# A change to a kernel

A Trainium2 kernel in Tile. Each change is traced through the code before it is run; then its result is given, and at the end why.

## The inputs

From the reference program:

~~~python
D_MODEL = 1024
BATCH = 1
SEQ = 2048
DEPTH = 1
DEC_BATCH = 8
DEC_SEQ = 16
PAST_LEN = 1024
CHUNK = 64
A_HEADS = 8
A_HEAD_DIM = 64
A_WIDTH = A_HEADS * A_HEAD_DIM
A_BAND_CHUNKS = 8
A_WINDOW = A_BAND_CHUNKS * CHUNK
A_BAND = A_WINDOW + CHUNK
MAX_REL = 256
B_HEADS = 4
B_HEAD_DIM = 64
B_WIDTH = B_HEADS * B_HEAD_DIM
CONV_W = 4
C_WIDTH = D_MODEL - A_WIDTH - B_WIDTH
C_GROUP = 16
C_GROUPS = C_WIDTH // C_GROUP
C_STATE = 64
D_FF = 4 * D_MODEL
IN_SIZES = (A_WIDTH, A_WIDTH, A_WIDTH, 3 * B_WIDTH, B_HEADS, B_HEADS, B_WIDTH, C_WIDTH)
IN_WIDTH = 3 * A_WIDTH + 4 * B_WIDTH + 2 * B_HEADS + C_WIDTH
DN_ALPHA = (2.0 * DEPTH) ** 0.25
DN_BETA = (8.0 * DEPTH) ** -0.25
LN_EPS = 1e-5
RMS_EPS = 1e-6
NEG_INF = -1e30
kernel_name = 'hymba_streaming_encoder_step'
_first_inputs = setup_inputs
_narrow_inputs = setup_inputs
~~~

## The kernel

This version passes the check below. Parts that the changes do not touch are left out, as marked.

~~~python
import math
from contextlib import ExitStack
import numpy as np
import concourse.bass as bass
import concourse.tile as tile
from concourse import mybir
F32 = mybir.dt.float32
F32R = mybir.dt.float32r
BF16 = mybir.dt.bfloat16
I32 = mybir.dt.int32
AF = mybir.ActivationFunctionType
OP = mybir.AluOpType
AX = mybir.AxisListType
PSUM = bass.MemoryType.PSUM
DM = 1024
# ... lines 16 to 19 left out
PARTS = ((0, 768, ((0, 384), (384, 384))),
# ... lines 21 to 24 left out
HPITCH = 8 * (16 * 128 + 16)
NDIAG = 4
# ... lines 27 to 31 left out
class K:
    def __init__(self, nc, tc, A):
        self.nc, self.tc, self.A = nc, tc, A
        self.es = ExitStack()
    def pool(self, name, bufs, space=None, es=None, side=None):
        kw = {"space": space} if space is not None else {}
        if side:
            kw["side"] = side
        if space != bass.MemoryType.DRAM:
            kw["reuse_waits"] = "tile"
        return (es or self.es).enter_context(self.tc.tile_pool(name=name, bufs=bufs, **kw))
    def split(self, hi, lo, src):
        nc = self.nc
        nc.scalar.copy(hi, src)
        nc.vector.tensor_tensor(lo, src, hi.bitcast(F32), OP.subtract)
    def mm3(self, out, lh, ll, rh, rl, first, last):
        mm = self.nc.tensor.matmul
        mm(out, lh, rh, start=first, stop=False)
        mm(out, lh, rl, start=False, stop=False)
        mm(out, ll, rh, start=False, stop=last)
    def ld(self, pool, name):
        t = pool.tile(list(self.A[name].shape), F32, name="ld_" + name)
        self.nc.sync.dma_start(t, self.A[name])
        return t
    def run(self, upto=99):
        nc, A = self.nc, self.A
        with self.es:
            self.cst = self.pool("cst", 1)
            self.dram = self.pool("dram", 1, bass.MemoryType.DRAM)
            d = self.dram
            def parts(name, rows):
                return [d.tile([rows, T], F32, name=f"{name}{j}") for j, (_, T, _) in enumerate(PARTS)]
            self.bT = parts("bT", 768)
            TA = (512, 512, 512, 640)
            self.qT, self.kT = ([d.tile([512, T], F32, name=f"{n}{j}") for j, T in enumerate(TA)]
                                for n in ("qT", "kT"))
            self.gT = parts("gT", 256)
            self.vS = [d.tile([T, 512], F32, name=f"vS{j}") for j, T in enumerate(TA)]
            self.baS = [d.tile([T, 8], F32, name=f"baS{j}") for j, (_, T, _) in enumerate(PARTS)]
            self.aD = d.tile([NDIAG, 4 * HPITCH], F32, name="aD")
            self.gD = d.tile([NTILE, 4, 128], F32, name="gD")
            self.tD = d.tile([2, NDIAG, 4 * HPITCH], F32, name="tD")
# ... lines 74 to 78 left out
            self.x1 = d.tile([NT, DM], F32, name="x1")
            self.ident = self.ld(self.cst, "c_ident")
# ... lines 81 to 96 left out
    def merge(self, *streams):
        now = [[0.0, i, g, p] for i, (g, p) in enumerate(streams)]
        while now:
            s = min(now)
            try:
                s[0] += next(s[2]) * s[3]
            except StopIteration:
                now.remove(s)
    def mix(self, upto):
        nc, A = self.nc, self.A
        bes, ses = ExitStack(), ExitStack()
        self.bp = self.pool("bp", 3, PSUM, es=bes, side="right")
        self.brp = self.pool("brp", 1, PSUM, es=bes, side="right")
        self.pp = self.pool("pp", 2, PSUM, es=ses)
        self.s5p = self.pool("s5p", 2, PSUM, es=ses)
# ... lines 112 to 120 stand in the diff
            self.b_pools(bes)
            for i in range(12):
                next(dense)
                if i % 6 == 5:
                    self.parts_done += 1
                for _ in range(PACE1):
# ... lines 127 to 133 stand in the diff
        nc.sync.dma_start(A["o_v"], self.vS[3])
        ses.close()
        bes.close()
    def deltanet(self):
        gates = -1
        def ready(t):
            return self.parts_done > min(t // 6, 2)
        for t in [0, 2, 4, 6, 8, 10, 16, 12, 14]:
# ... lines 142 to 147 left out
            blk = self.bw.tile([32 * n, 16, 16], F32, name="blk", tag="blk", bufs=2)
# ... lines 149 to 153 left out
            for x, (T, U) in zip(st, TU()):
                self.b_solve(x, T, U)
                o = self.bw.tile([128, 1, 4, 64], F32, name="o", tag="o", bufs=2)
# ... lines 157 to 163 left out
    def evac(self, dst, src, scale=None):
        self.nc.scalar.activation(dst, src, AF.Copy, scale=scale or 1.0)
# ... lines 166 to 181 left out
    def load_x(self, t0, groups):
        x = {}
        for z, (n0, n) in enumerate(groups):
# ... lines 185 to 192 left out
    def feat(self, idx, x, groups, out, by_group=False, w=None):
# ... lines 194 to 197 left out
        for m, z in todo:
            n = groups[z][1]
            ms = slice(m * 128, (m + 1) * 128)
# ... lines 201 to 204 left out
    def to_rows(self, dst, r0, c0, groups, scale=None):
        def out(m, z, ps):
# ... lines 207 to 209 left out
            self.nc.sync.dma_start(dst[r0 + m * 128:r0 + (m + 1) * 128, c0 + n0:c0 + n0 + n], st)
        return out
    def tok(self, src, nw, x, groups, out):
        w = self.weights(src, nw)
        for t in range(sum(n for _, n in groups) // 128):
            z, o = divmod(t, groups[0][1] // 128)
            ts = slice(o * 128, o * 128 + 128)
# ... lines 217 to 223 left out
    def project1(self, es):
# ... lines 225 to 228 left out
        for j, (t0, T, groups) in enumerate(PARTS):
            w = self.weights(A["w_inA"][0])
            x = self.load_x(t0, groups)
            def keep_u(m, z, ps):
# ... lines 233 to 235 left out
                nc.scalar.copy(up[m][:, 0:8, c0:c0 + n // 16], v[:, 7::-1])
# ... lines 237 to 269 left out
    def at(self, parts, t, rows=None):
        j, i = divmod(t, 6)
        return parts[j], slice(i * 128, i * 128 + 128)
    def at_a(self, parts, t):
        j = min(t // 4, 3)
        return parts[j], slice((t - 4 * j) * 128, (t - 4 * j) * 128 + 128)
    def rsqrt(self, pool, x, n, tag):
        V = self.nc.vector
# ... lines 278 to 286 left out
        for _ in range(3):
            V.tensor_tensor(s, cur, cur, OP.mult)
            V.tensor_tensor(s, s, xh, OP.mult)
            V.scalar_tensor_tensor(z, s, 1.5, cur, OP.add, OP.mult)
            cur = z
# ... lines 292 to 297 stand in the diff
        nc, A = self.nc, self.A
        V = nc.vector
        c = self.bc = self.pool("bc", 1, es=es, side="right")
# ... lines 301 to 307 stand in the diff
        self.ones = c.tile([128, 128], F32, name="ones")
        V.memset(self.ones, 1.0)
# ... lines 310 to 315 stand in the diff
            nc.gpsimd.memset(zb, 0.0)
            for t in range(NDIAG):
                for u in range(2):
                    nc.sync.dma_start(self.heads_ap(self.tD[u, t]), zb.rearrange("p (h i) -> p h i", h=4))
        def t4(name, *more):
# ... lines 321 to 327 left out
    def b_pools(self, es):
        self.bw = self.pool("bw", 1, es=es, side="right")
        self.bk = self.pool("bk", 3, es=es, side="right")
    def b_gates(self, j):
        nc = self.nc
        V, mm = nc.vector, nc.tensor.matmul
        t0, T, _ = PARTS[j]
        t0, n = t0 // 128, T // 128
        bw = self.bw
        sl = slice(t0, t0 + n)
        sh = [128, n, 4]
        ba = bw.tile([128, n, 8], F32, name="ba", tag="ba")
# ... lines 340 to 344 left out
        x, y, w = (bw.tile(sh, F32, name="bg" + q, tag="bg" + q) for q in "xyw")
        V.tensor_tensor(x, ba[:, :, 4:8], self.dtb.unsqueeze(1).to_broadcast(sh), OP.add)
# ... lines 347 to 351 left out
        V.tensor_scalar(w, w, 1.0, 1e-30, OP.subtract, OP.add)
# ... lines 353 to 356 left out
        V.tensor_tensor(g, g, self.nea.unsqueeze(1).to_broadcast(sh), OP.mult)
        ps = self.bp.tile([128, 512], F32, name="bps", tag="b", bufs=2)
# ... lines 359 to 363 left out
        mm(ps[:, 0:m], self.tri, gf[:, 0:m], start=True, stop=True)
        mm(ps[:, 128:128 + m], self.blk, gf[:, 0:m], start=True, stop=True)
        if j == 2:
            mm(ps[:, m:m + 4], self.tri16, gf[:, m:m + 4], start=True, stop=True)
            mm(ps[:, 128 + m:132 + m], self.blk16, gf[:, m:m + 4], start=True, stop=True)
        V.tensor_copy(fl(self.gc), ps[:, 0:4 * n])
        nc.scalar.activation(fl(self.egc), ps[:, 0:4 * n], AF.Exp)
        V.tensor_tensor(fl(self.kd), ps[:, 128:128 + 4 * n], fl(self.gc), OP.subtract)
# ... lines 372 to 374 left out
        gt = bw.tile([4 * n, 128], F32, name="gct", tag="gct")
        nc.scalar.activation(gt, pt[0:4 * n, 0:128], AF.Copy, scale=-1.0)
        nc.sync.dma_start(self.gD[sl].rearrange("t h i -> (t h) i"), gt)
        gs = bw.tile([128, m, 2], F32, name="gs", tag="gs")
        V.tensor_tensor(gs, gf[:, 0:m].unsqueeze(2).to_broadcast([128, m, 2]),
                        self.sel.unsqueeze(1).to_broadcast([128, m, 2]), OP.mult)
        ps = self.bp.tile([128, 512], F32, name="bps", tag="b", bufs=2)
        mm(ps[:, 0:2 * m], self.ones, gs.rearrange("p m c -> p (m c)"), start=True, stop=True)
        nc.scalar.activation(self.egt[:, t0:t0 + np_].rearrange("p t h c -> p (t h c)"), ps[:, 0:2 * m], AF.Exp)
        if j == 2:
            g16 = bw.tile([128, 4, 8], F32, name="g16", tag="g16")
            V.tensor_tensor(g16, self.g[:, 16].unsqueeze(2).to_broadcast([128, 4, 8]),
                            self.sel16.unsqueeze(1).to_broadcast([128, 4, 8]), OP.mult)
# ... lines 388 to 394 stand in the diff
        n = 1
        sam = t0 == 16
        bw, bk, bp = self.bw, self.bk, self.bp
        T = n * 128
# ... lines 399 to 401 left out
        s2 = bw.tile([128, 6, T], F32, name="s2", tag="s2")
        cv = bw.tile([128, 6, 8 if sam else 1, 3], F32, name="cv", tag="cv")
        for f in range(6):
            fr = slice(f * 128, (f + 1) * 128)
            if sam:
                cin = bw.tile([128, 8, 19], F32, name="cins", tag="cin", bufs=3)
# ... lines 408 to 412 left out
            else:
                cin = bw.tile([128, T + 3], F32, name="cin", tag="cin", bufs=3)
# ... lines 415 to 429 left out
            th = bw.tile([128, T], F32, name="th", tag="th", bufs=2)
            nc.scalar.activation(th, s2[:, f], AF.Tanh, scale=0.5)
            V.scalar_tensor_tensor(s2[:, f], th, 1.0, s2[:, f], OP.add, OP.mult)
        if sam:
# ... lines 434 to 436 left out
        qk = bw.tile([128, n, 8, 64], F32, name="qk", tag="qk", bufs=2)
        ss = bw.tile([128, n * 8], F32, name="ss", tag="ss", bufs=2)
        R = []
        for i in range(n):
            t = t0 + i
            ts = slice(i * 128, (i + 1) * 128)
# ... lines 443 to 445 left out
            nc.scalar.copy(qk[:, i], ps.rearrange("p (h d) -> p h d", h=8))
            sq = self.t2("sq").rearrange("p a (b d) -> p (a b) d", d=64)
# ... lines 448 to 452 left out
            r = bk.tile([128, 4, 128], F32, name="R", tag="R")
            V.tensor_tensor(r[:, :, 0:64], ps[:, 0:256].rearrange("p (h d) -> p h d", h=4),
                            self.hbeta[:, t].unsqueeze(2).to_broadcast([128, 4, 64]), OP.mult)
            R.append(r)
        V.tensor_scalar(ss, ss, 4e-6, None, OP.add)
        rn = self.rsqrt(bw, ss, n * 8, "bn").rearrange("p (t h) -> p t h", h=8)
        F = bw.tile([128, n, 6, 4], F32, name="F", tag="F", bufs=2)
        tt = slice(t0, t0 + n)
# ... lines 461 to 466 left out
        st = []
        for i in range(n):
            t = t0 + i
            def fb(j, m):
# ... lines 471 to 484 stand in the diff
            nc.gpsimd.tensor_tensor(as8(qdkb), qk[:, i], fb(2, 8), OP.mult)
            nc.gpsimd.tensor_tensor(R[i][:, :, 64:128], qk[:, i, 4:8], fb(4, 4), OP.mult)
            kd = bk.tile([128, 4, 64], F32, name="kdec", tag="kdec")
            V.tensor_tensor(kd, qk[:, i, 4:8], fb(5, 4), OP.mult)
            qknT = self.t2("qknT")
            qdT = bk.tile([128, 2, 128], F32, name="qdT", tag="qdT")
            kbT = bw.tile([128, 2, 128], F32, name="kbT", tag="kbT", bufs=2)
# ... lines 492 to 494 left out
            nc.scalar.copy(qknT, ps.rearrange("p (f t) -> p f t", f=4))
            ps = bp.tile([128, 512], F32, name="bps", tag="b", bufs=2)
            for f in range(4):
                nc.tensor.transpose(ps[:, f * 128:(f + 1) * 128], qdkb[:, f], self.ident)
# ... lines 499 to 519 stand in the diff
        nc = self.nc
        V = nc.vector
        bw = self.bw
        P = len(st) * 32
        Ti = bw.tile([P, 2, 16, 16], F32, name="Ti", tag="Ti", bufs=1)
        tp = bw.tile([P, 256], F32, name="tp", tag="tp")
        V.tensor_copy(Ti[:, 0], self.id16[:P])
        for j in range(15):
# ... lines 528 to 530 left out
            V.tensor_tensor(pr, blk[:, j, j + 1:16].unsqueeze(2).to_broadcast(sh),
                            Ti[:, 0, j:j + 1, 0:j + 1].to_broadcast(sh), OP.mult)
            V.tensor_tensor(Ti[:, 0, j + 1:16, 0:j + 1], Ti[:, 0, j + 1:16, 0:j + 1], pr, OP.subtract)
        V.tensor_copy(Ti[:, 1], Ti[:, 0].rearrange("p i j -> p j i"))
        def load():
            for i, s in enumerate(st):
                k = s["t"] % NDIAG
                TU = bw.tile([128, 2, 4, 128], F32, name="TU", tag="TU", bufs=3)
                for u in range(2):
                    nc.sync.dma_start(self.diag_ap(self.tD[u, k]), Ti[i * 32:(i + 1) * 32, u])
                    nc.sync.dma_start(TU[:, u], self.heads_ap(self.tD[u, k]))
                yield TU[:, 0], TU[:, 1]
        return load
    def b_solve(self, s, T, U):
        nc = self.nc
# ... lines 546 to 563 stand in the diff
        ws = bw.tile([128, 4, 64], F32, name="wsb", tag="wsb", bufs=2)
        V.tensor_copy(ws, px[:, :, 64:128])
        ps = bp.tile([128, 512], F32, name="bqs", tag="q", bufs=1)
        for p in range(2):
            nc.tensor.transpose(ps[:, p * 128:(p + 1) * 128],
                                ws[:, 2 * p:2 * p + 2].rearrange("p a d -> p (a d)"), self.ident)
        nc.scalar.copy(wT, ps[:, 0:256].rearrange("p (a t) -> p a t", a=2))
        s["X"], s["wT"] = R, wT
    def b_rec(self, st, o):
        nc = self.nc
        V, mm = nc.vector, nc.tensor.matmul
        S = self.S
        for i, s in enumerate(st):
            t, X, wT, qdT, qkT, kd = (s[k] for k in ("t", "X", "wT", "qdT", "qkT", "kd"))
            vn = self.bw.tile([128, 4, 64], F32, name="vn", tag="vn", bufs=2)
            for c in range(2):
                r = slice(c * 64, c * 64 + 64)
                ps = self.brp.tile([128, 512], F32, name="brs", tag="r")
                for p in range(2):
                    mm(ps[r, p * 128:(p + 1) * 128], wT[:, p, r], S[:, p], start=True, stop=True)
                V.tensor_tensor(vn[r], X[r, :, 0:64], ps[r, 0:256].rearrange("p (h e) -> p h e", h=4), OP.subtract)
                ps = self.brp.tile([128, 512], F32, name="brs", tag="r")
# ... lines 586 to 592 stand in the diff
                       vn[r, 2 * p:2 * p + 2].rearrange("p a d -> p (a d)"), start=True, stop=True)
                for h in range(4):
                    q = slice((h % 2) * 64, (h % 2) * 64 + 64)
                    V.scalar_tensor_tensor(S[q, h // 2, q], S[q, h // 2, q], self.egt[q, t, h, c:c + 1],
                                           ps[q, 256 + (h // 2) * 128 + q.start:256 + (h // 2) * 128 + q.stop],
                                           OP.mult, OP.add)
                nc.scalar.copy(o[r, i], ps[r, 0:256].rearrange("p (h e) -> p h e", h=4))
    def b_rec_sample(self, s, o):
        nc, A = self.nc, self.A
        V, mm = nc.vector, nc.tensor.matmul
        p_ = self.bw
        X, wT, qdT, qkT, kd = (s[k] for k in ("X", "wT", "qdT", "qkT", "kd"))
        def t4k(name):
            return p_.tile([128, 2, 4, 128], F32, name=name, tag="TU", bufs=3).rearrange("p a b c -> p (a b) c")
# ... lines 607 to 612 stand in the diff
                nc.gpsimd.memset(Sb, 0.0)
                nc.gpsimd.memset(xm, 0.0)
                for q in range(2):
                    r = slice(q * 64, q * 64 + 64)
                    V.tensor_copy(Sb[r, :, r], Sc[r, p])
                for b in range(8):
                    nc.gpsimd.tensor_copy(xm[:, b, b * 16:b * 16 + 16], src[:, p, b * 16:b * 16 + 16])
                for b in range(8):
# ... lines 621 to 627 stand in the diff
        V.tensor_tensor(vn, X[:, :, 0:64], ps[:, 0:256].rearrange("p (h e) -> p h e", h=4), OP.subtract)
        ps = self.brp.tile([128, 512], F32, name="brs", tag="r")
        through(ps, qdT, False)
        nc.scalar.copy(o[:, 0], ps[:, 0:256].rearrange("p (h e) -> p h e", h=4))
        for p in range(2):
            ps = self.brp.tile([128, 512], F32, name="brs", tag="r")
            for q in range(2):
                h = 2 * p + q
                r = slice(q * 64, q * 64 + 64)
                vm = self.t2("vm").rearrange("p a b -> p (a b)").rearrange("p (b e) -> p b e", b=8)
                V.tensor_tensor(vm, vn[:, h:h + 1].to_broadcast([128, 8, 64]),
                                self.sel16.unsqueeze(2).to_broadcast([128, 8, 64]), OP.mult)
                mm(ps[r], kd[:, h], vm.rearrange("p b e -> p (b e)"), start=True, stop=True)
                V.tensor_tensor(Sc[r, p], Sc[r, p], self.egt16[r, h].unsqueeze(2).to_broadcast([64, 8, 64]), OP.mult)
                V.tensor_tensor(Sc[r, p], Sc[r, p], ps[r].rearrange("p (b e) -> p b e", b=8), OP.add)
        nc.sync.dma_start(A["o_ss"], Sc)
    def b_out(self, t0, n, o):
        nc = self.nc
        V = nc.vector
        bw, bp = self.bw, self.bp
        T = n * 128
        of = o.rearrange("p t h e -> p (t h) e")
        sq = bw.tile([128, n * 4, 64], F32, name="osq", tag="po", bufs=4)
        nc.gpsimd.tensor_tensor(sq, of, of, OP.mult)
        ms = bw.tile([128, n * 4], F32, name="ms", tag="ms", bufs=2)
        V.tensor_reduce(ms, sq, AX.X, OP.add)
        V.tensor_scalar(ms, ms, 1.0 / 64, 1e-6, OP.mult, OP.add)
        rn = self.rsqrt(bw, ms, n * 4, "on")
        V.tensor_tensor(sq, of, rn.unsqueeze(2).to_broadcast([128, n * 4, 64]), OP.mult)
        g = bw.tile([128, 2, T], F32, name="gt", tag="po", bufs=4)
        gsrc, gs = self.at(self.gT, t0)
        gs = slice(gs.start, gs.start + T)
        nc.sync.dma_start(g, gsrc[:, gs].rearrange("(f p) t -> p f t", p=128))
        th = bw.tile([128, 2, T], F32, name="gth", tag="po", bufs=4)
        nc.scalar.activation(th, g, AF.Tanh, scale=0.5)
        V.scalar_tensor_tensor(g, th, 1.0, g, OP.add, OP.mult)
        ps = self.brp.tile([128, 512], F32, name="brs", tag="r")
# ... lines 665 to 670 left out
    def s5_setup(self):
        nc = self.nc
        V = nc.vector
        c = self.s5c
        tes = ExitStack()
        tp = self.pool("s5t", 1, es=tes, side="right")
        are, aim, ldt = self.ld(tp, "s5_are"), self.ld(tp, "s5_aim"), self.ld(tp, "s5_ldt")
        x1b, x2b = self.ld(tp, "s5_x1b"), self.ld(tp, "s5_x2b")
        self.x1c, self.x2c = self.ld(c, "s5_x1c"), self.ld(c, "s5_x2c")
        self.dI, self.h0 = self.ld(c, "s5_dI"), self.ld(c, "s5_h0")
        sg = self.ld(c, "c_sgn")
# ... lines 682 to 691 left out
        V.tensor_scalar(kk, kk, BIG, None, OP.subtract)
        c1 = 6.28125
        c2 = math.floor((2 * math.pi - c1) * 2 ** 21) / 2 ** 21
        c3 = float(np.float32(2 * math.pi - c1 - c2))
# ... lines 696 to 703 left out
        cs, sn = t16("cs"), t16("sn")
        V.tensor_tensor(cs, s, s, OP.mult)
        V.tensor_scalar(cs, cs, -2.0, 1.0, OP.mult, OP.add)
# ... lines 707 to 711 left out
        V.tensor_tensor(pr[:, 1], mag, cs, OP.mult)
# ... lines 713 to 719 left out
        V.tensor_scalar(l1, lr, 1.0, None, OP.subtract)
# ... lines 721 to 726 left out
        V.tensor_tensor(n1, n1, n2, OP.subtract)
# ... lines 728 to 733 left out
        crb = cr.unsqueeze(2).to_broadcast(S3)
        cib = cis.unsqueeze(2).to_broadcast(S3)
# ... lines 736 to 740 left out
        V.tensor_tensor(self.st2, self.st2, t1, OP.subtract)
        m1, m2 = tp.tile([128, 8, 16], F32, name="s5m1"), tp.tile([128, 8, 16], F32, name="s5m2")
        def cmul(dr, di, ar, ai, br, bi, n):
            if n > 1:
                br, bi = br.to_broadcast([128, n, 16]), bi.to_broadcast([128, n, 16])
            V.tensor_tensor(m1[:, :n], ar, br, OP.mult)
            V.tensor_tensor(m2[:, :n], ai, bi, OP.mult)
            V.tensor_tensor(dr, m1[:, :n], m2[:, :n], OP.subtract)
# ... lines 749 to 764 left out
        t2 = tp.tile([128, 16, 64], F32, name="s5tw")
        q1, q2 = t16("q1"), t16("q2")
        for l in range(11):
            n = 1 << max(l - 4, 0)
            V.tensor_tensor(q1, cs, cs, OP.mult)
            V.tensor_tensor(q2, sn, sn, OP.mult)
            if l >= 4:
                V.tensor_tensor(q1, q1, q2, OP.add)
                V.tensor_scalar(q1, q1, -0.5, 1.5, OP.mult, OP.add)
                V.tensor_tensor(cs, cs, q1, OP.mult)
                V.tensor_tensor(sn, sn, q1, OP.mult)
                o, t = slice(n, 2 * n), t2[:, :, 0:n]
                cb, sb = (x.unsqueeze(2).to_broadcast([128, 16, n]) for x in (cs, sn))
                V.tensor_tensor(Tc[:, :, o], Tc[:, :, 0:n], cb, OP.mult)
                V.tensor_tensor(t, Ts[:, :, 0:n], sb, OP.mult)
                V.tensor_tensor(Tc[:, :, o], Tc[:, :, o], t, OP.subtract)
# ... lines 781 to 783 left out
                V.tensor_tensor(q1, cs, cs, OP.mult)
                V.tensor_tensor(q2, sn, sn, OP.mult)
            V.scalar_tensor_tensor(sn, sn, 2.0, cs, OP.mult, OP.mult)
            V.tensor_tensor(cs, q1, q2, OP.subtract)
# ... lines 788 to 792 left out
        hs, h1 = self.ld(tp, "s5_h0s"), tp.tile([128, 16, 8], F32, name="s5h1")
        hf = self.hfin[:, :, 1:9]
        V.tensor_tensor(hf, self.h0, pr[:, 16].unsqueeze(2).to_broadcast([128, 16, 8]), OP.mult)
        V.tensor_tensor(h1, hs, self.pis[:, 16].unsqueeze(2).to_broadcast([128, 16, 8]), OP.mult)
        V.tensor_tensor(hf, hf, h1, OP.add)
        tes.close()
    def s5_psum(self):
        return self.s5p.tile([128, 512], F32, name="s5p", tag="sp")
    def s5(self):
        nc, A = self.nc, self.A
# ... lines 803 to 809 stand in the diff
        zt = s5m.tile([128, 2, 112], F32, name="zt")
        nc.gpsimd.memset(zt, 0.0)
        nc.sync.dma_start(self.kS.rearrange("(a g) h z -> (g h) a z", a=2)[:, :, 0:112], zt)
        for gb in range(16 // G):
            gs = slice(gb * G, gb * G + G)
# ... lines 815 to 820 left out
            for o in range(G):
                g = slice(gb * G + o, gb * G + o + 1)
                sh, sw = [128, 17, 16], [128, 16, 16]
                V.tensor_tensor(ZC[:, o], self.x1c[:, g].to_broadcast(sh), self.prs[:, :, g].to_broadcast(sh), OP.mult)
                nc.gpsimd.tensor_tensor(tz[:, o], self.x2c[:, g].to_broadcast(sh), self.pi[:, :, g].to_broadcast(sh),
                                        OP.mult)
                V.tensor_tensor(WB[:, o], self.st1[:, g].to_broadcast(sw), self.pr[:, 0:16, g].to_broadcast(sw),
                                OP.mult)
                nc.gpsimd.tensor_tensor(tw[:, o], self.st2[:, g].to_broadcast(sw),
                                        self.pis[:, 0:16, g].to_broadcast(sw), OP.mult)
            V.tensor_tensor(ZC, ZC, tz, OP.subtract)
# ... lines 832 to 838 left out
            nc.scalar.copy(WBt, ps.rearrange("p (g a b) -> p g a b", g=G, a=2))
            Kt = s5d.tile([16, G, 16, 16], F32, name="Kt", tag="Kt", bufs=1)
            ps = psum()
            for o in range(G):
                mm(ps[:16, o * 256:(o + 1) * 256], self.st1[:, gb * G + o],
                   ZC[:, o, 0:16].rearrange("p j h -> p (j h)"), start=True, stop=True)
            nc.scalar.copy(Kt, ps[:16].rearrange("p (a j h) -> p a j h", a=G, j=16))
# ... lines 846 to 848 left out
            for o in range(G):
                k = self.kS[gb * G + o]
                nc.sync.dma_start(Tm[:, o], bass.AP(tensor=k.tensor, offset=k.offset,
                                                    ap=[[16, 8], [KPITCH, 16], [1, 256]]))
            ps = psum()
            for o in range(G):
                for hf in range(2):
                    mm(ps[:, o * NC5:(o + 1) * NC5], WBt[:, o, hf], U[:, o, hf], start=hf == 0, stop=hf == 1)
            pv = ps[:, :G * NC5].rearrange("p (a c) -> p a c", a=G)
            V.tensor_tensor(self.hfin[:, gs, 1:9], self.hfin[:, gs, 1:9], pv[:, :, 128:136], OP.add)
            X, Z, B = (s5d.tile([128, G, 128], F32, name=n, tag=n, bufs=1) for n in ("sX", "sZ", "sB"))
# ... lines 860 to 865 left out
            lo, up = slice(0, 64), slice(64, 128)
            V.tensor_tensor(X, pv[:, :, 0:128], Tc, OP.mult)
            V.tensor_tensor(B[lo], pv[up, :, 0:128], Ts[up], OP.mult)
            V.tensor_tensor(B[up], pv[lo, :, 0:128], Ts[lo], OP.mult)
            V.tensor_tensor(X, X, B, OP.subtract)
            for o in range(G):
                g = gb * G + o
                V.tensor_tensor_scan(Z[:, o], self.rho[:, g:g + 1].to_broadcast([128, 128]), X[:, o], 0.0,
# ... lines 874 to 881 left out
            for hf in range(2):
                ps = psum()
                for o in range(G):
                    out = ps[:, o * NC5:(o + 1) * NC5]
                    mm(out, Tm[:, o, hf * 128:(hf + 1) * 128], U[:, o, 0], start=True, stop=False)
                    if hf:
                        mm(out, Tm[:, o, 0:128], U[:, o, 1], start=False, stop=False)
                    mm(out, ZC[:, o, 1 + hf * 8:9 + hf * 8].rearrange("p j h -> p (j h)"), HP[:, o],
# ... lines 890 to 900 left out
        glb = self.ld(zp, "glu_b")
# ... lines 902 to 904 left out
        for b in range(8):
            ts = slice(b * 2, b * 2 + 2)
# ... lines 907 to 919 left out
            for m in range(2):
                ps = psum()
                for k in range(2):
                    mm(ps[:, :2 * NC5], glw[:, k, m * 128:(m + 1) * 128], z[k].rearrange("p t c -> p (t c)"),
# ... lines 924 to 933 left out
    def attention(self, es):
# ... lines 935 to 939 left out
        self.sw = self.pool("sw", 1, es=es)
# ... lines 941 to 945 left out
        for h in range(8):
            rv = c.tile([128, 640], F32, name="rv", tag="rv")
            nc.sync.dma_start(rv, bass.AP(tensor=r.tensor, offset=r.offset + h * 767, ap=[[1, 128], [1, 640]]))
# ... lines 949 to 971 left out
    def a_kblock(self, b):
        nc = self.nc
        ks = self.ak.tile([128, 8, 512], F32R, name="kst", tag="kst")
        for i in range(4):
            kr = self.ak.tile([128, 4, 128], F32, name="kr", tag="kr", bufs=1)
            nc.sync.dma_start(kr, self.tsplit(self.kT, b * 4 + i))
            ts = slice(i * 128, (i + 1) * 128)
            for q in range(2):
                r, o = slice(q * 64, q * 64 + 64), slice(64 - q * 64, 128 - q * 64)
                hi = ks[r, q::2, ts]
                nc.scalar.copy(hi, kr[r])
                nc.vector.tensor_tensor(ks[o, q::2, ts], kr[r], hi.bitcast(F32), OP.subtract)
        self.kst[b] = ks
    def a_tile(self, i):
        nc = self.nc
        V = nc.vector
# ... lines 988 to 999 left out
        for q in range(2):
            rr, o = slice(q * 64, q * 64 + 64), slice(64 - q * 64, 128 - q * 64)
# ... lines 1002 to 1006 left out
    def a_scores(self, t, p):
        nc = self.nc
        V, mm = nc.vector, nc.tensor.matmul
# ... lines 1010 to 1041 left out
    def a_values(self, t, p, P):
        nc = self.nc
        V, mm = nc.vector, nc.tensor.matmul
# ... lines 1045 to 1085 left out
    def a_sample(self, b):
        nc, A = self.nc, self.A
        V, mm = nc.vector, nc.tensor.matmul
# ... lines 1089 to 1091 left out
        K = w.tile([128, 4, 528], F32, name="sK", tag="sK")
        nc.sync.dma_start(K[:, :, 0:512], A["ckT"][b])
        nc.sync.dma_start(K[:, :, 512:528], self.kT[3][:, o0:o0 + 16].rearrange("(f p) t -> p f t", p=128))
        vt = w.tile([128, 4, 512], F32, name="sV", tag="sV")
        nc.sync.dma_start(vt, A["cv"][b].rearrange("(j p) n -> p j n", p=128))
        vn = w.tile([16, 512], F32, name="sVn", tag="sVn")
# ... lines 1098 to 1116 left out
        ps = self.atp.tile([128, 512], F32, name="tps", tag="t")
        for j in range(4):
            nc.tensor.transpose(ps[:, j * 128:(j + 1) * 128], P[:, j * 128:(j + 1) * 128], self.ident)
        nc.scalar.copy(PT[:, 0:4], ps.rearrange("p (k t) -> p k t", t=128))
        ps = self.atp.tile([128, 512], F32, name="tps", tag="t")
# ... lines 1122 to 1124 left out
        for h in range(8):
            out = ob[(h % 2) * 64:(h % 2) * 64 + 64, h // 2, 0:16]
            hs, qs = slice(h * 64, h * 64 + 64), slice(h * 16, h * 16 + 16)
            for j in range(4):
                mm(out, vt[:, j, hs], PT[:, j, qs], start=j == 0, stop=False)
            mm(out, vn[:, hs], PT[0:16, 4, qs], start=False, stop=True)
        V.tensor_copy(self.sos[:, :, bs], ob[:, :, 0:16])
    def layer_norm(self, pool, y, g, b, tag):
        nc = self.nc
        V = nc.vector
# ... lines 1135 to 1142 left out
        V.scalar_tensor_tensor(y, y, mv[:, 0:1], g, OP.subtract, OP.mult)
        V.scalar_tensor_tensor(y, y, rn, b, OP.mult, OP.add)
    def bc_rows(self, pool, name):
        t = pool.tile([128, DM], F32, name="row_" + name)
        a = self.A[name]
        self.nc.sync.dma_start(t, bass.AP(tensor=a.tensor, offset=a.offset, ap=[[0, 128], [1, DM]]))
        return t
    def w_load(self, es):
        nc, A = self.nc, self.A
        wp = self.pool("wo", 1, es=es)
        self.woh, self.wol = (wp.tile([128, 8, DM], F32R, name="wo" + q) for q in "hl")
        self.wp = wp
    def w_part(self, k):
        nc = self.nc
        for n in range(2):
            ns = slice(n * 512, (n + 1) * 512)
# ... lines 1159 to 1161 left out
    def w_out(self, es):
        nc, A = self.nc, self.A
        V = nc.vector
# ... lines 1165 to 1173 left out
        for t in range(NTILE):
            ts = slice(t * 128, (t + 1) * 128)
# ... lines 1176 to 1180 left out
            x = rp.tile([128, DM], F32, name="xres", tag="xres", bufs=1)
            nc.sync.dma_start(x, A["x"][ts])
            ps = pp.tile([128, DM], F32, name="wops", tag="wops")
            for n in range(2):
                ns = slice(n * 512, (n + 1) * 512)
                for k in range(8):
                    self.mm3(ps[:, ns], mh[:, k], ml[:, k], wh[:, k, ns], wl[:, k, ns], k == 0, k == 7)
            y = rp.tile([128, DM], F32, name="y1", tag="y1")
            for n in range(2):
                ns = slice(n * 512, (n + 1) * 512)
# ... lines 1191 to 1207 left out
    def ffn(self, es):
        nc, A = self.nc, self.A
        V = nc.vector
# ... lines 1211 to 1218 left out
        bu = self.ld(cp, "b_up")
# ... lines 1220 to 1225 left out
        def load(t0, nt):
            n = nt * 64
            x4 = [[self.fxq[z].tile([128, 8, n], F32R, name=f"fx{q}{z}", tag=f"fx{q}{z}") for q in "hl"] for z in range(2)]
            for i in range(nt):
                x = self.fxq[0].tile([128, DM], F32, name="fx", tag="fx")
                nc.sync.dma_start(x, self.x1[(t0 + i) * 128:(t0 + i + 1) * 128])
                for hb in range(2):
# ... lines 1233 to 1236 left out
                    pv = ps.rearrange("p (k t) -> p k t", k=4)
                    a = i * 128
                    while a < (i + 1) * 128:
                        z = a // n
                        e = min((i + 1) * 128, (z + 1) * n)
                        hb4 = slice(hb * 4, hb * 4 + 4)
                        self.split(x4[z][0][:, hb4, a - z * n:e - z * n], x4[z][1][:, hb4, a - z * n:e - z * n],
                                   pv[:, :, a - i * 128:e - i * 128])
# ... lines 1245 to 1247 left out
        for bi, (t0, nt) in enumerate(blocks):
            T = nt * 128
# ... lines 1250 to 1252 left out
            for i in range(nt):
                y = cp.tile([128, DM], F32, name=f"fy{i}", tag=f"fy{i}")
                nc.sync.dma_start(y, self.x1[(t0 + i) * 128:(t0 + i + 1) * 128])
                ys.append(y)
            for c in range(8):
                wu, wd = [], []
                for down, dst in enumerate((wu, wd)):
                    for k in range(4):
                        dst.append(self.wpre.pop(0) if self.wpre else self.f_weights(rp, "fwr", down, c, k))
                hs = []
                hs = [[hp.tile([128, T], F32R, name=f"h{q}{m}", tag=f"h{q}{m}") for q in "hl"] for m in range(4)]
                for z in range(2):
                    for m in range(4):
                        hh, hl = hs[m]
                        zs = slice(z * n, (z + 1) * n)
                        ps = up.tile([128, 512], F32, name="fup", tag="fu")
                        for k in range(8):
                            ws = slice((k % 2) * 512 + m * 128, (k % 2) * 512 + m * 128 + 128)
# ... lines 1271 to 1276 left out
                        V.tensor_tensor(hl[:, zs], r, hh[:, zs].bitcast(F32), OP.subtract)
                if c == 7 and bi + 1 < len(blocks):
                    xs = load(*blocks[bi + 1])
                for i in range(nt):
                    ts = slice(i * 128, (i + 1) * 128)
                    for z in range(2):
                        zs = slice(z * 512, (z + 1) * 512)
# ... lines 1284 to 1294 left out
def host_consts():
    i = np.arange(128)
    c = {}
    c["c_ident"] = np.eye(128, dtype=np.float32)
    sg = np.ones((128, 2), np.float32)
# ... lines 1300 to 1302 left out
    J, I = i[:, None], i[None, :]
    def same(n):
        return J // n == I // n
    for n, tag in ((64, ""), (16, "16")):
        tri = (same(n) & (J <= I)).astype(np.float32)
# ... lines 1308 to 1314 stand in the diff
    a = {k: np.asarray(v) for k, v in inp.items()}
    d = host_consts()
    x = np.concatenate([a["x_prompt"].reshape(SEQ, DM), a["x_sample"].reshape(128, DM)], 0)
    d["x"] = x
    d["xT"] = np.ascontiguousarray(x.T)
# ... lines 1320 to 1323 left out
    d["w_inA"] = np.stack([chunk(c0, 256) for c0 in cols])
    d["w_inG"] = np.concatenate([chunk(1024, 256), chunk(2304, 8)], 2)
    def st(p, q):
        return np.ascontiguousarray(np.concatenate([p, q], 0))
    are, aim = a["c_a_re"][0].T, a["c_a_im"][0].T
    d["s5_are"], d["s5_aim"] = st(are, are), st(aim, aim)
    d["s5_ldt"] = np.ascontiguousarray(np.broadcast_to(a["c_log_dt"][0][None], (128, 16)))
# ... lines 1331 to 1334 left out
    dI = np.zeros((16, 16, 16), np.float32)
    ii = np.arange(16)
# ... lines 1337 to 1342 left out
    d["b_nw"] = np.concatenate([a["b_norm_w"][0]] * 2)[:, None]
    d["b_alog"] = np.broadcast_to(a["b_a_log"][0], (128, 4))
    d["b_dtb"] = np.broadcast_to(a["b_dt_bias"][0], (128, 4))
    d["b_hist"] = a["state_b_conv"][0].transpose(2, 0, 1).reshape(6, 128, 8, 3).transpose(1, 0, 2, 3)
    d["b_s0"] = a["state_b_ssm"][0].reshape(8, 2, 2, 64, 64).transpose(2, 3, 1, 0, 4)
    d["relrev"] = a["a_rel_bias"][0][:, np.minimum(129 + np.arange(767), 512)]
# ... lines 1349 to 1358 left out
    d["glu_b"] = np.ascontiguousarray(a["c_glu_b"][0].reshape(2, 128).T)
    return {k: np.ascontiguousarray(v) for k, v in d.items()}
OUTS = {"o_hc": (128, 16, 9), "o_cvs": (128, 6, 8, 3), "o_cvp": (128, 6, 3), "o_sp": (128, 2, 128),
        "o_ss": (128, 2, 8, 64), "o_k": (512, 640), "o_v": (640, 512), "o_y": (NT, DM)}
def kernel(**inputs):
# ... lines 1364 to 1380 left out
    C = np.ascontiguousarray
    return (C(y[:SEQ]).reshape(1, SEQ, DM), C(y[SEQ:]).reshape(8, 16, DM),
            C(k[:, :512].T).reshape(1, 1, 512, 8, 64), C(v[:512]).reshape(1, 1, 512, 8, 64),
            C(cvp.transpose(2, 1, 0)).reshape(1, 1, 3, 768), np.stack(S).reshape(1, 1, 4, 64, 64),
# ... lines 1385 to 1390 left out
~~~

## The check

Each version is built for the chip and then run in the instruction-level simulator with its race detector on. The run must end, and the outputs must be finite and agree with the reference within bounds. A version can fail by a data race, a semaphore race, a deadlock, NaN or inf, wrong values, a read of memory that it has not written, or a refusal by the build. The simulator fills memory that was never written with NaN and refuses most reads of bytes that still belong to an earlier tile. Tile gives a tile its slot at its first write; tiles of one tag take their slots in the order in which the code first writes them, while other ready work may be reordered; a deadlock over slots is found when the kernel is built.

## Change 1, to the kernel above

~~~diff
--- before.py
+++ after.py
@@ -112,9 +112,12 @@
         self.flip = 0
         self.parts_done = 0
         deltanet = self.deltanet()
+        self.s5c = self.pool("s5c", 1, es=ses)
         with ExitStack() as es:
             dense = self.project1(es)
-            for _ in range(6):
+            next(dense)
+            self.s5_setup()
+            for _ in range(5):
                 next(dense)
             self.parts_done = 1
             self.b_consts(bes)
@@ -127,7 +130,6 @@
                     next(deltanet)
             for _ in dense:
                 pass
-        self.s5c = self.pool("s5c", 1, es=ses)
         with ExitStack() as es:
             self.merge((self.project2(es), 1.0), (deltanet, PACE_B), (self.s5(), PACE_C))
         nc.sync.dma_start(A["o_k"], self.kT[3])
@@ -292,6 +294,8 @@
         return z
     def heads_ap(self, a):
         return bass.AP(tensor=a.tensor, offset=a.offset, ap=[[128, 128], [HPITCH, 4], [1, 128]])
+    def chunk_ap(self, a, c):
+        return bass.AP(tensor=a.tensor, offset=a.offset + c * (64 * 128 + 64), ap=[[128, 64], [HPITCH, 4], [1, 64]])
     def diag_ap(self, a):
         return bass.AP(tensor=a.tensor, offset=a.offset, ap=[[16 * 128 + 16, 32], [128, 16], [1, 16]])
     def b_consts(self, es):
@@ -301,7 +305,8 @@
         self.tri, self.tri16 = self.ld(c, "c_tri"), self.ld(c, "c_tri16")
         self.blk, self.blk16 = self.ld(c, "c_blk"), self.ld(c, "c_blk16")
         self.sel, self.sel16 = self.ld(c, "c_sel"), self.ld(c, "c_sel16")
-        self.moff, self.id16 = self.ld(c, "c_moff"), self.ld(c, "c_id16")
+        self.mtri, self.mtri16, self.moff = self.ld(c, "c_mtri"), self.ld(c, "c_mtri16"), self.ld(c, "c_moff")
+        self.id16 = self.ld(c, "c_id16")
         self.cw, self.cb, self.nw = self.ld(c, "b_cw"), self.ld(c, "b_cb"), self.ld(c, "b_nw")
         self.nea, self.dtb = self.ld(c, "b_alog"), self.ld(c, "b_dtb")
         self.hist = self.ld(c, "b_hist")
@@ -310,6 +315,9 @@
         V.tensor_scalar(self.nw, self.nw, 0.5, None, OP.mult)
         nc.scalar.activation(self.nea, self.nea, AF.Exp)
         V.tensor_scalar(self.nea, self.nea, -1.0, None, OP.mult)
+        self.CT = [c.tile([128, 4, 128], F32, name=f"CT{i}") for i in range(2)]
+        for x in self.CT:
+            nc.gpsimd.memset(x, 0.0)
         with ExitStack() as tes:
             tp = self.pool("bct", 1, es=tes, side="right")
             zb = tp.tile([128, 512], F32, name="zb")
@@ -388,7 +396,7 @@
             mm(ps[:, 256:288], self.ones, g16.rearrange("p h c -> p (h c)"), start=True, stop=True)
             nc.scalar.activation(self.egt16.rearrange("p h c -> p (h c)"), ps[:, 256:288], AF.Exp)
     def t2(self, name, tag="pa"):
-        return self.bw.tile([128, 4, 128], F32, name=name, tag=tag, bufs=7 if tag == "pa" else 3)
+        return self.bw.tile([128, 4, 128], F32, name=name, tag=tag, bufs=5 if tag == "pa" else 1)
     def b_pre(self, t0, blk, bi):
         nc, A = self.nc, self.A
         V, mm = nc.vector, nc.tensor.matmul
@@ -471,14 +479,16 @@
                 return F[:, i, j:j + m // 4].rearrange("p a h -> p (a h)").unsqueeze(2).to_broadcast([128, m, 64])
             def as8(x):
                 return x.rearrange("p a (b d) -> p (a b) d", d=64)
-            DT, DM_ = self.t2("DT"), self.t2("DM")
+            DT, DM_ = (bw.tile([128, 4, 64], F32, name=x, tag=x, bufs=2) for x in ("DT", "DM"))
             gd = self.gD[t]
-            nc.sync.dma_start(DT, bass.AP(tensor=gd.tensor, offset=gd.offset, ap=[[0, 128], [128, 4], [1, 128]]))
+            for c in range(2):
+                nc.sync.dma_start(DT[c * 64:c * 64 + 64], bass.AP(tensor=gd.tensor, offset=gd.offset + c * 64,
+                                                                  ap=[[0, 64], [128, 4], [1, 64]]))
             for h in range(4):
                 nc.scalar.activation(DT[:, h], DT[:, h], AF.Relu, bias=self.gc[:, t, h:h + 1])
             nc.scalar.activation(DT, DT, AF.Exp, scale=-1.0)
-            tri = self.tri16 if sam else self.tri
-            nc.gpsimd.tensor_tensor(DM_, DT, tri.unsqueeze(1).to_broadcast([128, 4, 128]), OP.mult)
+            tri = self.mtri16 if sam else self.mtri
+            nc.gpsimd.tensor_tensor(DM_, DT, tri.unsqueeze(1).to_broadcast([128, 4, 64]), OP.mult)
             qkn = self.t2("qkn")
             V.tensor_tensor(as8(qkn), qk[:, i], fb(0, 8), OP.mult)
             qdkb = self.t2("qdkb")
@@ -499,21 +509,24 @@
             pv = ps.rearrange("p (f t) -> p f t", f=4)
             nc.scalar.copy(qdT, pv[:, 0:2])
             nc.scalar.copy(kbT, pv[:, 2:4])
-            at = bw.tile([128, 4, 128], F32, name="at", tag="at", bufs=2)
-            qkT = bk.tile([128, 4, 128], F32, name="qkT", tag="qkT")
+            at = bw.tile([128, 4, 64], F32, name="at", tag="at", bufs=2)
+            qkT = bk.tile([128, 4, 64], F32, name="qkT", tag="qkT")
             for q in range(2):
                 r = slice(q * 64, q * 64 + 64)
                 ps = bp.tile([128, 512], F32, name="bps", tag="b", bufs=2)
-                pv = ps.rearrange("p (k h i) -> p k h i", k=2, h=2)
-                for k, (rh, dst) in enumerate(((kbT, at), (qknT, qkT))):
+                pv = ps[:, 0:256].rearrange("p (k h i) -> p k h i", k=2, h=2)
+                for k, rh in enumerate((kbT, qknT)):
                     for p in range(2):
-                        mm(pv[:, k, p], qknT[r, 2 + p], rh[r, p], start=True, stop=True)
+                        for c in range(2):
+                            cs = slice(c * 64, c * 64 + 64)
+                            mm(pv[cs, k, p], qknT[r, 2 + p, cs], rh[r, p, cs], start=True, stop=True)
                 for k, (dst, dec) in enumerate(((at, DT), (qkT, DM_))):
                     V.tensor_tensor(dst[:, q::2], pv[:, k], dec[:, q::2], OP.mult)
-            nc.sync.dma_start(self.heads_ap(self.aD[t % NDIAG]), at)
+            for c in range(2):
+                nc.sync.dma_start(self.chunk_ap(self.aD[t % NDIAG], c), at[c * 64:c * 64 + 64])
             nc.sync.dma_start(blk[bi * 32:bi * 32 + 32], self.diag_ap(self.aD[t % NDIAG]))
             if not sam:
-                nc.gpsimd.tensor_tensor(at, at, self.moff.unsqueeze(1).to_broadcast([128, 4, 128]), OP.mult)
+                nc.gpsimd.tensor_tensor(at, at, self.moff.unsqueeze(1).to_broadcast([128, 4, 64]), OP.mult)
             st.append(dict(t=t, R=R[i], kd=kd, qdT=qdT, qkT=qkT, ao=None if sam else at))
         return st[0]
     def b_inverse(self, st, blk):
@@ -546,18 +559,21 @@
         V, mm = nc.vector, nc.tensor.matmul
         bw, bk, bp = self.bw, self.bk, self.bp
         R, ao = s["R"], s["ao"]
-        def heads(lhs, rhs):
+        def heads(lhs, rhs, n=128):
             ps = bp.tile([128, 512], F32, name="bqs", tag="q", bufs=1)
             for h in range(4):
-                mm(ps[:, h * 128:(h + 1) * 128], lhs[:, h], rhs[:, h], start=True, stop=True)
-            return ps.rearrange("p (h i) -> p h i", h=4)
+                mm(ps[:, h * n:(h + 1) * n], lhs[:, h], rhs[:, h], start=True, stop=True)
+            return ps[:, 0:4 * n].rearrange("p (h i) -> p h i", h=4)
         R3 = R
         if ao is not None:
-            CT = self.t2("CT", "so")
-            nc.scalar.copy(CT, heads(T, ao))
-            for _ in range(3):
-                x, R3 = R3, self.t2("R3", "so")
-                V.tensor_tensor(R3, R, heads(CT, x), OP.subtract)
+            CT = self.CT[s["t"] % 2]
+            px = heads(T, ao, 64)
+            for c in range(2):
+                r = slice(c * 64, c * 64 + 64)
+                nc.scalar.copy(CT[r, :, r], px[r])
+            R3 = self.t2("R3", "so")
+            for i in range(3):
+                V.tensor_tensor(R3, R, heads(CT, R3 if i else R), OP.subtract)
         px = heads(U, R3)
         nc.scalar.copy(R, px)
         wT = bk.tile([128, 2, 128], F32, name="wT", tag="wT")
@@ -586,7 +602,7 @@
                 for p in range(2):
                     mm(ps[r, p * 128:(p + 1) * 128], qdT[:, p, r], S[:, p], start=True, stop=False)
                     for h in (2 * p, 2 * p + 1):
-                        mm(ps[r, h * 64:(h + 1) * 64], qkT[r, h, r], vn[r, h], start=False, stop=h % 2 == 1)
+                        mm(ps[r, h * 64:(h + 1) * 64], qkT[r, h], vn[r, h], start=False, stop=h % 2 == 1)
                 for p in range(2):
                     mm(ps[:, 256 + p * 128:256 + (p + 1) * 128],
                        kd[r, 2 * p:2 * p + 2].rearrange("p a d -> p (a d)"),
@@ -607,6 +623,11 @@
         Sc = t4k("Sc").rearrange("p a c -> p (a c)").rearrange("p (a b e) -> p a b e", a=2, b=8)
         for q in range(2):
             nc.sync.dma_start(Sc[q * 64:(q + 1) * 64], A["b_s0"][q])
+        qkf = self.t2("qkf")
+        nc.gpsimd.memset(qkf, 0.0)
+        for c in range(2):
+            r = slice(c * 64, c * 64 + 64)
+            V.tensor_copy(qkf[r, :, r], qkT[r])
         def through(ps, src, last):
             for p in range(2):
                 Sb, xm = t4k("Sb"), t4k("xm")
@@ -621,7 +642,7 @@
                     mm(ps[:, p * 128:(p + 1) * 128], xm[:, b], Sb[:, b], start=b == 0, stop=last and b == 7)
                 if not last:
                     for h in (2 * p, 2 * p + 1):
-                        mm(ps[:, h * 64:(h + 1) * 64], qkT[:, h], vn[:, h], start=False, stop=h % 2 == 1)
+                        mm(ps[:, h * 64:(h + 1) * 64], qkf[:, h], vn[:, h], start=False, stop=h % 2 == 1)
         ps = self.brp.tile([128, 512], F32, name="brs", tag="r")
         through(ps, wT, True)
         vn = p_.tile([128, 4, 64], F32, name="vns", tag="vn", bufs=2)
@@ -803,7 +824,6 @@
         V, mm = nc.vector, nc.tensor.matmul
         psum = self.s5_psum
         G = 2
-        self.s5_setup()
         mes = ExitStack()
         s5m = self.pool("s5m", 1, es=mes, side="right")
         s5d = self.pool("s5d", 2, es=mes, side="right")
@@ -1308,7 +1328,10 @@
         c["c_tri" + tag] = tri
         c["c_blk" + tag] = same(n).astype(np.float32)
         c["c_sel" + tag] = (i[:, None] // n == np.arange(128 // n)[None]).astype(np.float32)
-    c["c_moff"] = (same(64) & (J // 16 < I // 16)).astype(np.float32)
+    J, I = i[:, None] % 64, i[None, :64]
+    c["c_mtri"] = (J <= I).astype(np.float32)
+    c["c_mtri16"] = (same(16) & (J <= I)).astype(np.float32)
+    c["c_moff"] = (J // 16 < I // 16).astype(np.float32)
     c["c_id16"] = np.broadcast_to(np.eye(16, dtype=np.float32), (128, 16, 16)).copy()
     return c
 def layout(inp):
~~~

### Trace

1. The hunks in the diff's order.
   - `mix`: pool `s5c` opens before `project1`, and `s5_setup()` runs after one `next(dense)`, followed by five more.
   - `chunk_ap`: a new DRAM pattern over `aD`.
   - `b_consts`: loads `mtri`, `mtri16` and a narrower `moff`; adds tiles `CT0` and `CT1`, set to zero.
   - `t2`: tag "pa" goes from 7 to 5 buffers, "so" from 3 to 1.
   - `b_pre`: `DT`, `DM_`, `at` and `qkT` become [128, 4, 64]; there are per-chunk matmuls and per-chunk DMAs.
   - `b_solve`: `heads` takes `n`; `CT` is persistent; one `R3` is updated in place.
   - `b_rec`: reads `qkT[r, h]`.
   - `b_rec_sample`: builds `qkf`.
   - `s5`: loses the setup call.
   - `host_consts`: the masks change.

2. Host masks. After `J, I = i[:, None] % 64, i[None, :64]`, does `same(16)` still use the old 128-wide `J, I`? `same` is a nested function reading the enclosing variables when called, so it gives a [128, 64] array. `c_mtri16` has the same shape. At partition 70, J = 6, so ones stand at I = 6..15, which are tokens 70..79 of chunk 1. `c_moff` no longer needs `same(64)`, since the column now counts inside the row's own chunk. The loops over `tri` finish before the rebinding, and the printed rest uses neither name. `ld` takes its shape from `A[name].shape`; the declaration of inputs is left out.

3. `DT`. For c = 1 the DMA reads `gd.offset + 64` with `[[0, 64], [128, 4], [1, 64]]`, so partitions 64..127 get -gc of tokens 64..127 per head, at most element 3*128 + 127 = 511 of 512. The two DMAs fill all 128 partitions before the four Relu activations. Adding bias `gc[j]`, clamping, and taking exp(-x) gives a decay of at most 1, finite also where j > i. `gD` is still written in `b_gates`.

4. Score matmuls. `pv` is [128, 2, 2, 64] over columns 0..255. For q = 0, c = 1, p = 0: stationary `qknT[0:64, 2, 64:128]`, moving `kbT[0:64, 0, 64:128]`, output partitions 64..127 and 64 columns. K = M = 64, with starts at 0 or 64, matches the 32-aligned tile positions.
   Can the `start=True` flags destroy something in the bank? The Trainium skill's PSUM page says the flag clears written-bits over bank and quadrants, not data, and nothing here accumulates. Do different row tiles meet in one bank? Each `ps` is used with one `r` only; the other q takes another tile. Column tiles may share the bank. All of 256 columns by 128 partitions are written by 2*2*2 matmuls before VectorE reads `pv[:, k]`, a [128, 2, 64] operand matching `dst[:, q::2]` and `dec[:, q::2]`.

5. `aD`. Does the diagonal read meet bytes no longer written? Chunk c starts at c*(64*128 + 64) = 8256c, row pitch 128, head pitch HPITCH = 16512. Diagonal block 4 starts at 4*2064 = 8256, equal to chunk 1's start. Block 7 starts at 14448, which is row 112, column 112, inside chunk 1. Blocks 8 to 31 move on by HPITCH per head. Every block lies in a written 64x64 square. Old code wrote and read these DRAM bytes through the same sort of hand-made pattern, and Tile's tracking covers the two writers as it covers any writer of the tile. The in-place mask of `at` follows the two DMA reads, a tracked write after read.

6. `b_solve`. `heads(T, ao, 64)` computes sum over k of T[k, m] ao[k, i]. T holds only diagonal 16x16 blocks, so row m draws from its own chunk, and column i keeps its chunk meaning. `CT[r, :, r]` is [64, 4, 64], as is `px[r]`. Off-chunk squares stay at the zeros of `nc.gpsimd.memset(x, 0.0)`, and no other line writes them. If successive solves land on one index of `s["t"] % 2`, the next copy waits for the earlier matmul readers, so that is only serialisation.
   `R3` in place: trip 0 multiplies `R`, writes `R3`; trip 1's matmuls read `R3` into PSUM, and the subtract, which needs all four results, then overwrites it. After three trips the value equals the old chain. With one "so" slot, is there a cycle? One tile is live per solve and its last reader is `heads(U, R3)`, which needs only the "q" bank, freed by the preceding subtract. No cycle.

7. "pa" with five slots. `DT` and `DM_` left the tag; `sq`, `qkn`, `qdkb`, `qknT` remain in `b_pre`, plus any hidden use. In the sample step `qkf` is written, then four `vm` tiles come after `through(ps, qdT, False)`, the last reader of `qkf`. First writes follow code order, and no printed holder waits for a later tile of the tag.

8. Recurrence. `qkT[r, h]` is [64, 64] with token rows and chunk-local columns, the same numbers as the former `qkT[r, h, r]`. In the sample, `qkf` is zeroed on GpSimd, then VectorE copies both diagonal squares; Tile orders the two engines. `qkf[:, h]` is [128, 128] and fully written, and `mtri16` keeps each 16-token sequence apart.

9. `s5_setup` moved. It reads `self.s5c`, loaded inputs and its own tiles; the printed lines take nothing from the projections. The count of `next(dense)` stays 1 + 5 = 6. Pool nesting: `s5c` is on `ses` before the project pools of `es`; `s5t` opens and closes on the right before `b_consts` opens `bc`. `s5` created nothing else before the old call. `hfin`, which setup writes, is first used in `s5`, later.

10. Space. `s5c` now lives beside `project1` and the delta pools. Per partition those shrink: "pa" -4 KiB, "so" -4, `at` -2, `qkT` -3, against `DT`/`DM` +4, `CT` +4, masks about +0.25, a net of about -4.75 KiB. `s5c`'s size and `project1`'s pools are in left-out lines, so the total cannot be formed.

11. Forecast. The indices, masks and orderings above agree, and no fault was found. The riskiest new access is the read of `CT` with its off-chunk squares, closed by the one-time memset; for `aD`, block 4 at 8256 meets chunk 1 exactly. What remains open is the unseen space during `project1`. The version is expected to pass.

Verdict before the run: it passes the check (chance of passing: 80 in 100).

### Result

The version passed the check.

## Why change 1 passed

A near version deadlocked:

~~~text
DeadlockException: Deadlock detected!
Tile DT_8705 (needed by I-8707, InstDMACopy from kernel.py::485) is waiting for a slot of tag 'DT' (without tag= or offset=, a tile's tag is its name) of pool 'bw' (bufs=2); all of that tag's slots are held by DT_7690, DT_8055.
Tile Ti_9206 (needed by I-9208, InstTensorCopy from kernel.py::539) is waiting for a slot of tag 'Ti' (without tag= or offset=, a tile's tag is its name) of pool 'bw' (bufs=1); all of that tag's slots are held by Ti_8192.
Tile xm_7359 (needed by I-7361, InstMemset from kernel.py::635) is waiting for a slot of tag 'TU' of pool 'bw' (bufs=3); all of that tag's slots are held by Sb_7358, Sc_7350, qkf_7353.
[cut]
~~~

From that version to this one:

~~~diff
--- before.py
+++ after.py
@@ -624,5 +624,5 @@
         for q in range(2):
             nc.sync.dma_start(Sc[q * 64:(q + 1) * 64], A["b_s0"][q])
-        qkf = t4k("qkf")[:, 0:4]
+        qkf = self.t2("qkf")
         nc.gpsimd.memset(qkf, 0.0)
         for c in range(2):
~~~

The tightest place is the slots of tag `TU` in `b_rec_sample`. The helper `t4k` puts every tile it makes on `tag="TU", bufs=3`. `Sc` takes one slot and keeps it until `nc.sync.dma_start(A["o_ss"], Sc)`. Each pass over `p` in `through` then first-writes `Sb` and `xm`, and the matmul `mm(ps[:, p * 128:(p + 1) * 128], xm[:, b], Sb[:, b], ...)` needs both at once. So `Sc`, `Sb` and `xm` fill all three slots.

The line `qkf = self.t2("qkf")` keeps the new tile out of that tag. It goes to "pa", with five slots, and stays live only until `through(ps, qdT, False)`; the `vm` tiles of the same tag come afterwards.

The near version had `t4k("qkf")[:, 0:4]`, a fourth live tile on three slots. Its message names them: `xm_7359` waits while `Sb_7358`, `Sc_7350` and `qkf_7353` hold `TU`. `Sb` cannot be released before matmuls that read `xm`, and `qkf` is still to be read in the second `through`. The `DT` and `Ti` waits in the message are likely consequences further down the same stream. The deciding rule, a slot held until its tile's last access, comes from the code's tags with the message.

On a chip. No chip run of this version is shown, and a pass in the simulator leaves that open.

The trace in hindsight. Step 7 comes nearest to the deciding place: it puts `qkf` on "pa" and finds `through(ps, qdT, False)` to be its last reader. It never counts tag `TU`, where `Sc`, `Sb` and `xm` take exactly 3 of 3 slots, so the closest risk stayed unexamined; step 11 named `CT` and `aD` instead. The recounts hold: 4*2064 = 8256, row 112 column 112 = 14448, and -13 + 8.25 = -4.75 KiB. Steps 2, 7, 9 and 10 leaned on left-out lines; the pass settles the space doubt of step 10 and the input declaration of step 2.

To carry over. When a change adds a scratch tile that stays live across a helper called later, count the tiles of its tag that must be live together inside that helper against `bufs`, and do so for the tag it avoids as well as the tag it joins.
